# A change to a kernel

A Trainium2 kernel in raw Bass. Each change is traced through the code before it is run; then its result is given, and at the end why.

## The inputs

From the reference program:

~~~python
D_MODEL = 1024
BATCH = 1
SEQ = 256
DEPTH = 2
FOX_HEADS = 8
FOX_HEAD_DIM = 64
FOX_W = FOX_HEADS * FOX_HEAD_DIM
FORGET_BIAS_MEAN = 3.0
FORGET_W_SCALE = 0.1
RET_HEADS = 8
RET_QK_DIM = 64
RET_V_DIM = 128
RET_QK_W = RET_HEADS * RET_QK_DIM
RET_V_W = RET_HEADS * RET_V_DIM
RET_CHUNK = 128
MLA_HEADS = 8
MLA_Q_RANK = 384
MLA_KV_RANK = 256
MLA_NOPE_DIM = 64
MLA_ROPE_DIM = 32
MLA_V_DIM = 64
MLA_QK_DIM = MLA_NOPE_DIM + MLA_ROPE_DIM
MLA_V_W = MLA_HEADS * MLA_V_DIM
N_BRANCHES = 3
Q_BLOCK = 128
ROPE_THETA = 10000.0
RMS_EPS = 1e-6
D_FF = 3584
N_EXPERTS = 8
TOP_K = 2
N_DENSE = (DEPTH + 1) // 2
N_MOE = DEPTH // 2
IN_SPLITS = (FOX_W, FOX_W, FOX_W, FOX_HEADS,
             RET_QK_W, RET_QK_W, RET_V_W, RET_V_W,
             MLA_Q_RANK, MLA_KV_RANK, MLA_ROPE_DIM,
             N_BRANCHES * D_MODEL)
D_IN = 3 * FOX_W + FOX_HEADS + 2 * RET_QK_W + 2 * RET_V_W + MLA_Q_RANK + MLA_KV_RANK + MLA_ROPE_DIM + N_BRANCHES * D_MODEL
~~~

The reference program's inputs, by name, type and shape:

~~~text
x: float32 [1, 256, 1024]
norm_mix_w: float32 [2, 1024]
w_in: float32 [2, 1024, 8360]
fox_f_bias: float32 [2, 8]
ret_gn_w: float32 [2, 1024]
mla_q_norm_w: float32 [2, 384]
mla_kv_norm_w: float32 [2, 256]
mla_w_uq: float32 [2, 384, 768]
mla_w_uk: float32 [2, 256, 512]
mla_w_uv: float32 [2, 256, 512]
w_br_fox: float32 [2, 512, 1024]
w_br_ret: float32 [2, 1024, 1024]
w_br_mla: float32 [2, 512, 1024]
w_out: float32 [2, 1024, 1024]
norm_ffn_w: float32 [2, 1024]
dense_w_gate: float32 [1, 1024, 3584]
dense_w_up: float32 [1, 1024, 3584]
dense_w_down: float32 [1, 3584, 1024]
moe_w_router: float32 [1, 1024, 8]
moe_w_gate: float32 [1, 8, 1024, 3584]
moe_w_up: float32 [1, 8, 1024, 3584]
moe_w_down: float32 [1, 8, 3584, 1024]
final_norm_w: float32 [1024]
~~~

## The kernel

This version passes the check below. Parts that the changes do not touch are left out, as marked.

~~~python
from contextlib import ExitStack
import numpy as np
import concourse.bass as bass
from concourse import mybir
F32 = mybir.dt.float32
F32R = mybir.dt.float32r
I32 = mybir.dt.int32
ALU = mybir.AluOpType
ACT = mybir.ActivationFunctionType
AX = mybir.AxisListType
P = 128
D = 1024
SEQ = 256
# ... lines 14 to 16 left out
RET_K, RET_V = 64, 128
# ... lines 18 to 20 left out
D_FF = 3584
N_EXPERTS = 8
EPS = 1e-6
THETA = 10000.0
NB = SEQ // P
KC = D // P
# ... lines 27 to 35 left out
CONST_PARTS = dict(ident=P, causal=2 * P, cum=2 * P, decay=HEADS * 2 * P, ret_cos=NB * RET_K,
                   ret_sin=NB * RET_K, mla_cos=NB * ROPE, mla_sin=NB * ROPE, iota=P,
                   before=N_EXPERTS * N_EXPERTS)
# ... lines 39 to 45 left out
PARAM_AT = dict(mix=0, ffn=DEPTH * KC, gn=2 * DEPTH * KC, qn=3 * DEPTH * KC,
# ... lines 47 to 70 left out
MIX_RING = 4
FFN_RING = 6
PAIR_RING = 3
AHEAD = 2
FT = 512
N_FT = D_FF // FT
DENSE_STEP = 6
N_DENSE_TURNS = D_FF // 256 // 2
EXPERT_G = 6 * N_FT
# ... lines 80 to 88 left out
    def side(what, k=0):
# ... lines 90 to 157 left out
class Tiles:
    def __init__(self):
        self.number, self.act, self.dve = {}, [], []
        a = d = 0
        for layer in range(DEPTH):
            for step in PLAN:
                if step[0] == "turn" or (step[0] == "granule" and step[2] == 0):
                    self.number[layer, step[1]] = len(self.act)
                    by_act, by_dve = takers(step[1])
# ... lines 167 to 169 left out
TILES = Tiles()
# ... lines 171 to 181 left out
def right_in(step):
    if step[1] == "cumulate":
        yield "cumulate", 0
    elif step[1] == "softmax" and 1 <= step[2] < 17 or step[1] == "retention" and step[2]:
# ... lines 186 to 189 left out
def use_of_6(layer, what, k):
    return USE_OF_6[layer, what, k]
def use_of_7(layer, what, k):
    return USE_OF_7[layer, what, k]
def turn_count(layer, tile):
    return TURNS[layer, tile] + 1
# ... lines 196 to 204 stand in the diff
G_DENSE = MIX_G
G_MOE = G_MIX[1] + MIX_G
N_GRANULES = G_MOE + 2 * N_EXPERTS * EXPERT_G
class Stream:
    def __init__(self):
        self.slot, self.loads, self.before = [], [], []
        loads, last = [0] * FFN_RING, [None] * FFN_RING
        for g in range(N_GRANULES):
            if g < G_DENSE:
                s = g % MIX_RING
            elif g < G_MIX[1]:
# ... lines 216 to 225 left out
STREAM = Stream()
# ... lines 227 to 234 left out
EXPERT_ORDER = expert_order()
def build(nc, x, norm_mix_w, w_in, fox_f_bias, ret_gn_w, mla_q_norm_w, mla_kv_norm_w, mla_w_uq,
# ... lines 237 to 240 left out
    def sb(name, shape, dtype=F32):
        return ctx.enter_context(nc.sbuf_tensor(name, shape, dtype))
    def sem(name):
        return ctx.enter_context(nc.semaphore(name))
    with ctx:
        x_sb = sb("x_sb", [P, NB, D])
# ... lines 247 to 270 left out
        K = 1024
# ... lines 272 to 308 left out
        forget = sb("forget", [P, 4, NB, HEADS])
        bn = sb("bn", [P, HEADS, NB, 6])
        ret_stat = sb("ret_stat", [P, NB, HEADS, 2])
        ret_dev = sb("ret_dev", [P, NB, HEADS])
        prob_T = sb("prob_T", [P, 2, 384])
        raw_high = at("X", ARENA - 4 * GCOLS * 2, "raw_high", [P, FFN_RING - MIX_RING, GCOLS])
        d_silu = at("X", 0, "d_silu", [P, 2, 512])
        d_act = at("X", 4 * K, "d_act", [P, 2, 512])
        d_act_hi = at("X", 8 * K, "d_act_hi", [P, 2, 512], F32R)
        d_act_lo = at("X", 12 * K, "d_act_lo", [P, 2, 512], F32R)
# ... lines 319 to 325 stand in the diff
        xg_lo = at("X", 34 * K, "xg_lo", [P, KC, P], F32R)
        e_silu = at("X", 38 * K, "e_silu", [P, 2, FT])
        e_act = at("X", 42 * K, "e_act", [P, 2, FT])
        e_actT_hi = at("X", 46 * K, "e_actT_hi", [P, 2, 4, P], F32R)
        e_actT_lo = at("X", 50 * K, "e_actT_lo", [P, 2, 4, P], F32R)
        y_hi = at("X", 54 * K, "y_hi", [P, D], F32R)
        y_lo = at("X", 58 * K, "y_lo", [P, D], F32R)
        assert 62 * K <= ARENA - 4 * GCOLS * 2
        rt = at("X", 46 * K, "rt", [P, 6, NB, N_EXPERTS])
        pairs = at("X", 50 * K, "pairs", [P, 2, NB, N_EXPERTS, N_EXPERTS])
# ... lines 336 to 342 stand in the diff
            "consts_in", "small_in", "x_in", "rows_in", "final_in"))
        raw_in = [sem(f"raw_in{i}") for i in range(FFN_RING)]
        hi_split, lo_split = sem("hi_split"), sem("lo_split")
        granule_used = sem("granule_used")
        act_step, dve_step = sem("act_step"), sem("dve_step")
        params_turned, params_ready = sem("params_turned"), sem("params_ready")
        zeroed = sem("zeroed")
        router_hi_ready, router_lo_ready = sem("router_hi_ready"), sem("router_lo_ready")
        tile_act, tile_dve = sem("tile_act"), sem("tile_dve")
        turned_ready = sem("turned_ready")
        source_ready = sem("source_ready")
        deviation = sem("deviation")
        logits_abs, log_terms, forget_ready = sem("logits_abs"), sem("log_terms"), sem("forget_ready")
        scores_ready, scores_taken = sem("scores_ready"), sem("scores_taken")
# ... lines 357 to 371 stand in the diff
        stored = sem("stored")
        def const(name, *dims):
            v = cst[:, CONST_AT[name]:CONST_AT[name] + CONST_PARTS[name]]
            if len(dims) == 1:
                v = v.rearrange("p (a b) -> p a b", a=dims[0])
            return v
        ident = const("ident")
# ... lines 379 to 381 left out
        iota = const("iota")
        def channel_weights(what, layer, n):
            first = PARAM_AT[what] + layer * n
# ... lines 385 to 403 left out
            if tile.startswith("gate"):
# ... lines 405 to 413 left out
        GRANULE = {}
# ... lines 415 to 427 left out
        def expert_granule(p, e):
            what, i, half = EXPERT_ORDER[p]
            if what == "down":
                rows = slice(FT * i + 256 * half, FT * i + 256 * (half + 1))
                return 2, D, moe_w_down[0, e, rows, :].rearrange("(k p) c -> p k c", p=P)
            w = moe_w_gate if what == "gate" else moe_w_up
            return 4, FT, w[0, e, 512 * half:512 * (half + 1), FT * i:FT * (i + 1)].rearrange(
                "(k p) c -> p k c", p=P)
# ... lines 436 to 442 left out
        SOURCES = 8
# ... lines 444 to 459 left out
        def token_dst(tile, b):
            if tile == "ff":
                return forget[:, 0, b, :], HEADS
            if tile[:2] in ("uq", "rv"):
                n, buffer = int(tile[2]), mq[:, b].rearrange("p h d -> p (h d)") if tile[:2] == "uq" else rv[:, b]
                cols = 384 if tile[:2] == "uq" else 512
# ... lines 466 to 470 left out
        def turn_sources(tile):
# ... lines 472 to 474 left out
            else:
                if tile[:-1] in ("norm", "ffn", "oretT"):
                    src, first, n = (o_ret if tile[:-1] == "oretT" else normed), 4 * int(tile[-1]), 4
                elif tile[:-1] == "mergedT":
                    src, first, n = merged[int(tile[-1])], 0, 4
                else:
                    src, first, n = dict(cqT=(cq, 0, 3), ckvT=(ckvkr, 0, 2), rqT=(rq, 0, 4), rkT=(rk, 0, 4))[tile]
# ... lines 482 to 484 left out
        def turn_target(layer, tile):
# ... lines 486 to 492 left out
            first = 4 * int(tile[-1])
            weights = channel_weights(what, layer, KC)[first:first + 4] if what else None
            return hT_hi, hT_lo, weights, first, 4
        def plain_target(tile):
            if tile[:3] in ("mqT", "mkT"):
                first = 4 * int(tile[3])
# ... lines 499 to 502 left out
        def _(sp):
            sp.dma_start(cst[:], consts).then_inc(consts_in, 16)
            sp.dma_start(x_sb[:], x.rearrange("a (b p) d -> p (a b) d", p=P)).then_inc(x_in, 16)
            at_row = 0
            for w in (norm_mix_w, norm_ffn_w, ret_gn_w, mla_q_norm_w, mla_kv_norm_w):
                rows = w.rearrange("l (c p) -> (l c) p", p=P)
                n = rows.shape[0]
                sp.dma_start(params[at_row:at_row + n, :], rows).then_inc(small_in, 16)
                at_row += n
            sp.dma_start(forget_bias[:].rearrange("p l h -> p (l h)"),
                         fox_f_bias.rearrange("l h -> (l h)").partition_broadcast(P)).then_inc(small_in, 16)
            sp.dma_start(router_raw[:], moe_w_router[0].rearrange("(k p) e -> p k e", p=P)).then_inc(small_in, 16)
            def load(g, granule, loaded_before=None):
                s = STREAM.slot[g]
                n, cols, source = granule
                sp.dma_start(raw_slot(s)[:, 0:n * cols].rearrange("p (k c) -> p k c", k=n),
                             source).then_inc(raw_in[s], 16)
            def mixer(layer):
                for g in range(G_MIX[layer], G_MIX[layer] + MIX_G):
                    if STREAM.before[g] is not None:
                        sp.wait_ge(lo_split, STREAM.before[g] + 1)
                    load(g, GRANULE[g])
            mixer(0)
            for p in range(DENSE_STEP):
                if p < MIX_RING:
                    sp.wait_ge(lo_split, STREAM.before[G_DENSE + p] + 1)
                else:
                    sp.wait_ge(source_ready, SOURCES)
                load(G_DENSE + p, dense_granule(p, 0))
            with sp.Fori(1, N_DENSE_TURNS) as turn:
                for p in range(DENSE_STEP):
# ... lines 534 to 559 stand in the diff
            sp.dma_start(out.rearrange("a (b p) d -> p (a b) d", p=P), result[:]).then_inc(stored, 16)
            sp.wait_ge(stored, 16)
        @block.tensor
        def _(pe):
            mm = nc.tensor.matmul
            def three(dst, sides, moving, start, stop):
                mm(dst, sides[0], moving[0], start=start, stop=False)
                mm(dst, sides[0], moving[1], start=False, stop=False)
                return mm(dst, sides[1], moving[0], start=False, stop=stop)
            def split_arrived(g):
                pe.wait_ge(hi_split, g + 1)
                pe.wait_ge(lo_split, g + 1)
# ... lines 572 to 584 left out
            def granule(layer, g, tile, j, last):
                bank = 2 * (TILES.number[layer, tile] % 2)
                hi, lo, ready = operand(tile)
                n, cols, _ = GRANULE[g]
# ... lines 589 to 606 left out
                else:
                    for b in range(NB):
                        for k in range(n):
                            kk = 4 * j + k
# ... lines 611 to 613 left out
            def turn(layer, tile):
# ... lines 615 to 617 left out
                else:
                    pe.wait_ge(source_ready, SOURCES * layer + SOURCE_OF[tile])
                bank = 2 * (TILES.number[layer, tile] % 2)
# ... lines 621 to 685 left out
            def retention_values(layer, r):
# ... lines 687 to 694 left out
                mm(ps[:, 7, P:2 * P], pt[:, 2 * P:3 * P], rv[:, 1, vh], start=False, stop=True).then_inc(right_ready, 1)
            def side(layer, what, k):
                if what == "cumulate":
# ... lines 698 to 703 left out
                    mm(ps[:, 7, P:2 * P], log_f[:, 1], cum[:, 0:P], start=False, stop=True).then_inc(right_ready, 1)
# ... lines 705 to 728 left out
            nc.tensor.transpose(ps[:, 4, 0:N_PARAM], params[:], ident[0:N_PARAM, 0:N_PARAM]).then_inc(params_turned, 1)
# ... lines 730 to 735 left out
            with pe.Fori(0, N_DENSE_TURNS) as turn_no:
                g0 = turn_no * DENSE_STEP
                for p in range(DENSE_STEP):
                    g = G_DENSE + p
                    pe.wait_ge(hi_split, g0 + g + 1)
                    pe.wait_ge(lo_split, g0 + g + 1)
# ... lines 742 to 751 left out
                    else:
# ... lines 753 to 755 left out
                        for c in range(2):
                            for b in range(NB):
                                for n in range(2):
                                    tok = slice(SEQ * c + P * b, SEQ * c + P * (b + 1))
# ... lines 760 to 771 left out
            for b in range(NB):
                dst = ps[:, 4, N_EXPERTS * b:N_EXPERTS * (b + 1)]
                for k in range(KC):
                    tok = slice(P * b, P * (b + 1))
                    three(dst, (hT_hi[:, k, tok], hT_lo[:, k, tok]), (router_hi[:, k], router_lo[:, k]), k == 0, False)
                    i = mm(dst, hT_lo[:, k, tok], router_lo[:, k], start=False, stop=k == KC - 1)
            i.then_inc(logits_ready, 1)
            pe.wait_ge(chosen_ready, 1)
            chosen = [rt[:, CHOSEN, b] for b in range(NB)]
            own, whole = cum[:, 0:P], cum[:, P:2 * P]
            E8 = N_EXPERTS
            mm(ps[:, 5, 0:E8], own, chosen[0], start=True, stop=True)
            mm(ps[:, 5, E8:2 * E8], whole, chosen[0], start=True, stop=False)
# ... lines 785 to 832 stand in the diff
                                          (wh[:, c, cols], wl[:, c, cols]), i == 0 and f == 0,
                                          i == N_FT - 1 and f == 3)
                    else:
# ... lines 836 to 864 stand in the diff
            steps = [0]
            def then(i):
                steps[0] += 1
                i.then_inc(act_step, 1)
                act.wait_ge(act_step, steps[0])
            def split(g, turn=0, loads=0, used=0):
                s = STREAM.slot[g]
                act.wait_ge(raw_in[s], turn * (16 * loads) + 16 * STREAM.loads[g])
                if g >= PAIR_RING:
                    act.wait_ge(granule_used, turn * used + (g - PAIR_RING + 1))
                n = width(g)
                af(w_hi[:, g % PAIR_RING, 0:n], raw_slot(s)[:, 0:n], ACT.Copy).then_inc(hi_split, 1)
# ... lines 877 to 887 left out
            def take(layer, tile, g):
                bank = 2 * (TILES.number[layer, tile] % 2)
# ... lines 890 to 901 left out
                elif tile.startswith("gate"):
                    i = af(gates[gate_slot(tile)][:], ps[:, bank:bank + 2, :], ACT.Sigmoid)
                else:
                    dst, cols = token_dst(tile, 0)
                    i = af(dst, ps[:, bank, 0:cols], ACT.Copy)
                i.then_inc(tile_act, 1)
            def turned_tile(layer, tile):
                act.wait_ge(turned_ready, turn_count(layer, tile))
                bank = 2 * (TILES.number[layer, tile] % 2)
                hi, _, weights, first, n = turn_target(layer, tile)
# ... lines 912 to 922 left out
            def heads_split(layer, u):
                act.wait_ge(heads_ready, 4 * layer + u + 1)
                hi = ofoxT_hi if u < 2 else omlaT_hi
                af(hi[:, 2 * (u % 2):2 * (u % 2) + 2], ps[:, 4 + u % 2].rearrange("p (c t) -> p c t", c=2),
                   ACT.Copy).then_inc(heads_act, 1)
            def side(layer, what, k):
                if what in ("norm_mix", "norm_ffn"):
                    if what == "norm_mix" and layer == 0:
                        act.wait_ge(x_in, 16)
                    elif what == "norm_mix":
                        act.wait_ge(x_summed, 1)
# ... lines 934 to 936 left out
                elif what == "forget":
                    act.wait_ge(logits_abs, layer + 1)
                    then(af(forget[:, 2], forget[:, 1], ACT.Exp, scale=-1.0))
                    af(forget[:, 3], forget[:, 2], ACT.Ln, bias=1.0).then_inc(log_terms, 1)
# ... lines 941 to 947 left out
                elif what == "cumulate":
                    act.wait_ge(right_ready, use_of_7(layer, "cumulate", 0) + 1)
                    af(cum_T[:], ps[:, 7, 0:SEQ], ACT.Copy).then_inc(right_act, 1)
                elif what == "softmax":
                    if k < 16:
                        n = 16 * layer + k
                        act.wait_ge(row_max_ready, n + 1)
                        for b in range(NB):
                            cols = slice(P * b, P * b + P * (b + 1))
# ... lines 957 to 960 left out
                    if 1 <= k < 17:
                        act.wait_ge(right_ready, use_of_7(layer, "softmax", k - 1) + 1)
                        af(prob_T[:, (k - 1) % 2], ps[:, 7, 0:384], ACT.Copy).then_inc(right_act, 1)
                    if k >= 2 and (k - 2) % 4 == 3:
                        heads_split(layer, (k - 2) // 4)
                elif what == "retention" and k:
                    act.wait_ge(right_ready, use_of_7(layer, "retention", k - 1) + 1)
                    af(o_ret[:, :, RET_V * (k - 1):RET_V * k], ps[:, 7, 0:SEQ].rearrange("p (b e) -> p b e", b=NB),
                       ACT.Copy).then_inc(right_act, 1)
                elif what == "ret_norm":
                    act.wait_ge(ret_var_ready, HEADS * (layer + 1))
                    af(ret_dev[:], ret_stat[:, :, :, 1], ACT.Sqrt, bias=eps_col[:]).then_inc(ret_dev_ready, 1)
            def mixer(layer):
                g = G_MIX[layer]
                if layer == 0:
                    for first in range(AHEAD):
# ... lines 977 to 984 stand in the diff
                    elif step[0] == "turn":
                        turned_tile(layer, step[1])
                    else:
                        side(layer, *step[1:])
            act.wait_ge(zeroed, 1)
            act.wait_ge(small_in, 16 * 7)
            af(router_hi[:], router_raw[:], ACT.Copy).then_inc(router_hi_ready, 1)
            act.wait_ge(params_turned, 1)
            af(param_T[:], ps[:, 4, 0:N_PARAM], ACT.Copy).then_inc(params_ready, 1)
            act.wait_ge(params_ready, 1)
            mixer(0)
            with act.Fori(0, N_DENSE_TURNS) as turn_no:
                def silu(i):
                    act.wait_ge(granule_used, turn_no * DENSE_STEP + (G_DENSE + 2 * i + 1))
                    af(d_silu[:, i], ps[:, 2 * i, :], ACT.Silu).then_inc(d_silu_ready, 1)
                def hi_part(i):
                    act.wait_ge(d_act_ready, turn_no * 2 + (i + 3))
                    af(d_act_hi[:, i], d_act[:, i], ACT.Copy).then_inc(d_hi_ready, 1)
# ... lines 1003 to 1010 left out
                        hi_part(1)
            mixer(1)
            act.wait_ge(h_wide_ready, 1)
            af(h_hi[:], normed[:], ACT.Copy).then_inc(h_hi_ready, 1)
            act.wait_ge(logit_max_ready, 1)
# ... lines 1016 to 1052 stand in the diff
            last.then_inc(final_sq, 1)
            act.wait_ge(final_sq, 1)
            af(stat[:, 16:16 + NB], stat[:, 0:NB], ACT.Sqrt, bias=eps_col[:], scale=1.0 / D).then_inc(deviation, 1)
        @block.vector
        def _(dve):
            v = nc.vector
# ... lines 1059 to 1063 left out
            def split(g, turn=0, loads=0, used=0):
                s = STREAM.slot[g]
                dve.wait_ge(hi_split, turn * used + (g + 1))
                n = width(g)
                v.tensor_tensor(w_lo[:, g % PAIR_RING, 0:n], raw_slot(s)[:, 0:n],
                                w_hi.bitcast(F32)[:, g % PAIR_RING, 0:n], ALU.subtract).then_inc(lo_split, 1)
# ... lines 1070 to 1076 left out
            def take(layer, tile, g):
                bank = 2 * (TILES.number[layer, tile] % 2)
# ... lines 1079 to 1088 left out
                elif tile[:-1] in ("fox", "ret", "mla"):
                    branch, half = ("fox", "ret", "mla").index(tile[:-1]), int(tile[-1])
                    gate = f"gate{branch}{half}"
# ... lines 1092 to 1099 left out
                elif tile[:-1] == "out":
                    cols = slice(512 * int(tile[-1]), 512 * (int(tile[-1]) + 1))
                    i = v.tensor_tensor(x_sb[:, :, cols], x_sb[:, :, cols], ps[:, bank:bank + 2, :], ALU.add)
                else:
                    dst, cols = token_dst(tile, 1)
                    i = v.tensor_copy(dst, ps[:, bank + 1, 0:cols])
                i.then_inc(tile_dve, 1)
            def turned_tile(layer, tile):
                bank = 2 * (TILES.number[layer, tile] % 2)
                hi, lo, weights, first, n = turn_target(layer, tile)
# ... lines 1110 to 1138 left out
            def side(layer, what, k):
                if what in ("norm_mix", "norm_ffn"):
# ... lines 1141 to 1143 left out
                    i.then_inc(source_ready, 1)
                elif what == "forget":
# ... lines 1146 to 1150 left out
                    v.scalar_tensor_tensor(az, z, -1.0, z, ALU.mult, ALU.max).then_inc(logits_abs, 1)
                elif what == "latent_norm":
# ... lines 1153 to 1161 left out
                    i.then_inc(source_ready, 1)
                elif what == "cumulate":
                    dve.wait_ge(right_act, use_of_7(layer, "cumulate", 0) + 1)
                    v.tensor_scalar(neg_cum_T[:], cum_T[:], -1.0, None, ALU.mult).then_inc(neg_cum_ready, 1)
                elif what == "mla_rope_q":
                    tile_act_done(layer, "uq1")
                    dve.wait_ge(tile_dve, TILES.dve[TILES.number[layer, "uq1"]])
                    rope(mq[:, :, :, NOPE:], ROPE // 2, const("mla_cos"), const("mla_sin")).then_inc(source_ready, 1)
                elif what == "mla_make_k":
# ... lines 1171 to 1173 left out
                    v.tensor_copy(mk[:, :, :, NOPE:], kr.broadcast_to([P, NB, HEADS, ROPE])).then_inc(source_ready, 1)
                elif what in ("ret_rope_q", "ret_rope_k"):
# ... lines 1176 to 1178 left out
                    rope(t[:], RET_K // 2, const("ret_cos"), const("ret_sin")).then_inc(source_ready, 1)
                elif what == "softmax":
                    if k < 16:
# ... lines 1182 to 1186 left out
                        for b in range(NB):
                            cols = slice(P * b, P * b + P * (b + 1))
# ... lines 1189 to 1194 left out
                        v.tensor_scalar(stat[:, at_neg:at_neg + 2], stat[:, mx:mx + 2], -1.0, None,
                                        ALU.mult).then_inc(row_max_ready, 1)
                    if k < 16:
# ... lines 1198 to 1201 left out
                        for b in range(NB):
                            cols = slice(P * b, P * b + P * (b + 1))
# ... lines 1204 to 1224 left out
                elif what == "ret_norm":
                    dve.wait_ge(ret_dev_ready, layer + 1)
                    then(v.reciprocal(ret_dev[:], ret_dev[:]))
                    for b in range(NB):
                        for r in range(HEADS):
                            cols = slice(RET_V * r, RET_V * (r + 1))
                            i = v.tensor_scalar(o_ret[:, b, cols], o_ret[:, b, cols], ret_stat[:, b, r, 0:1],
                                                ret_dev[:, b, r:r + 1], ALU.subtract, ALU.mult)
                    then(i)
                    tile_act_done(layer, "rg1")
                    v.tensor_tensor(o_ret[:], o_ret[:], rg[:], ALU.mult).then_inc(source_ready, 1)
            def mixer(layer):
                g = G_MIX[layer]
                if layer == 0:
                    for first in range(AHEAD):
# ... lines 1240 to 1247 stand in the diff
                    elif step[0] == "turn":
                        turned_tile(layer, step[1])
                    else:
                        side(layer, *step[1:])
            v.memset(eps_col[:], EPS)
            v.memset(stat[:], 0.0)
# ... lines 1254 to 1259 left out
            with dve.Fori(0, N_DENSE_TURNS) as turn_no:
                def multiply(i):
                    dve.wait_ge(granule_used, turn_no * DENSE_STEP + (G_DENSE + 2 * i + 2))
                    dve.wait_ge(d_silu_ready, turn_no * 2 + (i + 1))
                    v.tensor_tensor(d_act[:, i], d_silu[:, i], ps[:, 2 * i + 1, :], ALU.mult).then_inc(d_act_ready, 1)
# ... lines 1265 to 1267 left out
                for p in range(DENSE_STEP):
                    split(G_DENSE + p + AHEAD, turn_no, 1, DENSE_STEP)
# ... lines 1270 to 1273 left out
                    if p == 3:
                        multiply(1)
                    if p == 4:
                        lo_part(1)
            dve.wait_ge(d_summed, 1)
            v.tensor_tensor(x_sb[:].rearrange("p b (n c) -> p (b n) c", n=2),
# ... lines 1280 to 1285 stand in the diff
                            ALU.mult).then_inc(h_wide_ready, 1)
            dve.wait_ge(h_hi_ready, 1)
            v.tensor_tensor(h_lo[:], normed[:], h_hi.bitcast(F32)[:], ALU.subtract).then_inc(h_lo_ready, 1)
            logits = rt[:, LOGITS]
            dve.wait_ge(logits_ready, 1)
            then(v.tensor_copy(logits, ps[:, 4, 0:NB * N_EXPERTS].rearrange("p (b e) -> p b e", b=NB)))
            then(v.tensor_reduce(stat[:, 42:44], logits, AX.X, ALU.max))
            v.tensor_scalar(stat[:, 44:46], stat[:, 42:44], -1.0, None, ALU.mult).then_inc(logit_max_ready, 1)
            full = [P, NB, N_EXPERTS, N_EXPERTS]
            other = logits.unsqueeze(2).broadcast_to(full)
            this = logits.unsqueeze(3).broadcast_to(full)
            before = const("before").rearrange("p (i j) -> p i j", i=N_EXPERTS)
# ... lines 1298 to 1306 left out
            then(v.tensor_reduce(stat[:, 52:54], rt[:, WEIGHTS], AX.X, ALU.add))
            then(v.reciprocal(stat[:, 54:56], stat[:, 52:54]))
            then(v.tensor_tensor(rt[:, WEIGHTS], rt[:, WEIGHTS],
                                 stat[:, 54:56].unsqueeze(2).broadcast_to([P, NB, N_EXPERTS]), ALU.mult))
            dve.wait_ge(ranks_ready, 1)
            then(v.tensor_tensor(rt[:, RANKS], rt[:, CHOSEN],
                                 ps[:, 5, 0:NB * N_EXPERTS].rearrange("p (b e) -> p b e", b=NB), ALU.mult))
            for half in range(2):
                dst = route[:, N_EXPERTS * half:N_EXPERTS * (half + 1)]
                v.tensor_scalar(dst[:, :, 0:2], rt[:, RANKS].rearrange("p b e -> p e b"), -1.0 - P * half, None, ALU.add)
                v.tensor_copy(dst[:, :, 2:4], rt[:, WEIGHTS].rearrange("p b e -> p e b"))
# ... lines 1318 to 1371 stand in the diff
            for b in range(NB):
                i = v.scalar_tensor_tensor(result[:, b], x_sb[:, b], stat[:, 24 + b:25 + b], final_row[:],
                                           ALU.mult, ALU.mult)
            i.then_inc(final_in, 1)
_INS = ["x", "norm_mix_w", "w_in", "fox_f_bias", "ret_gn_w", "mla_q_norm_w", "mla_kv_norm_w", "mla_w_uq",
        "mla_w_uk", "mla_w_uv", "w_br_fox", "w_br_ret", "w_br_mla", "w_out", "norm_ffn_w", "dense_w_gate",
# ... lines 1378 to 1396 left out
~~~

## The check

Each version is built for the chip and then run in the instruction-level simulator with its race detector on. The run must end, and the outputs must be finite and agree with the reference within bounds. A version can fail by a data race, a semaphore race, a deadlock, NaN or inf, wrong values, a read of memory that it has not written, or a refusal by the build. The simulator fills memory that was never written with NaN and refuses most reads of bytes that still belong to an earlier tile.

## Change 1, to the kernel above

~~~diff
--- before.py
+++ after.py
@@ -196,9 +196,14 @@
 def gate_slot(tile):
     branch, half = int(tile[4]), int(tile[5])
     return (branch + 3 * half) % 5
-MISC_USES = 1 + N_FT + 4
+N_PARTS = 4
+MISC_USES = N_PARTS + 1 + N_FT
 MISC_ACT = 1 + N_FT
-MISC_DVE = N_FT + 4
+MISC_DVE = N_PARTS + N_FT
+def misc_taken(u, E, half):
+    a = max(u - N_PARTS + 1, 0)
+    d = u + 1 if u < N_PARTS else u
+    return E * MISC_ACT + (1 + a), E * MISC_DVE + (1 + max(d, 0) + N_PARTS * half)
 LOGITS, EXPS, CHOSEN, BEATEN, WEIGHTS, RANKS = range(6)
 MIX_G = sum(s[0] == "granule" for s in PLAN)
 G_MIX = [0, MIX_G + N_DENSE_TURNS * DENSE_STEP]
@@ -319,7 +324,7 @@
         h_hi = at("X", 8 * K, "h_hi", [P, NB, D], F32R)
         h_lo = at("X", 16 * K, "h_lo", [P, NB, D], F32R)
         ffn_w_row = at("X", 24 * K, "ffn_w_row", [P, D])
-        route = sb("route", [P, 16, 4])
+        route = sb("route", [P, 2 * N_EXPERTS + 1, 4])
         onehot = at("X", 28 * K, "onehot", [P, NB, P], F32R)
         onehot_T = at("X", 29 * K, "onehot_T", [P, SEQ], F32R)
         xg_hi = at("X", 30 * K, "xg_hi", [P, KC, P], F32R)
@@ -336,7 +341,8 @@
         final_row = at("X", 0, "final_row", [P, D])
         result = at("X", 8 * K, "result", [P, NB, D])
         final_scratch = at("X", 16 * K, "final_scratch", [P, NB, D])
-        here = sb("here", [P, 4])
+        ranks_next = sb("ranks_next", [P, NB])
+        weights_here = sb("weights_here", [P, NB])
         most = sb("most", [P, 1], I32)
         ps = ctx.enter_context(nc.psum_tensor("ps", [P, 8, 512], F32))
         consts_in, small_in, x_in, rows_in, final_in = (sem(n) for n in (
@@ -357,15 +363,16 @@
         row_max_ready, prob_exp, prob_ready = sem("row_max_ready"), sem("prob_exp"), sem("prob_ready")
         right_ready, right_act, neg_cum_ready = sem("right_ready"), sem("right_act"), sem("neg_cum_ready")
         heads_ready, heads_act, heads_dve = sem("heads_ready"), sem("heads_act"), sem("heads_dve")
-        x_summed, here_ready, final_sq = sem("x_summed"), sem("here_ready"), sem("final_sq")
+        x_summed, final_sq = sem("x_summed"), sem("final_sq")
+        ranks_copied, weights_copied = sem("ranks_copied"), sem("weights_copied")
         ret_var_ready, ret_dev_ready = sem("ret_var_ready"), sem("ret_dev_ready")
         h_wide_ready, h_hi_ready, h_lo_ready = sem("h_wide_ready"), sem("h_hi_ready"), sem("h_lo_ready")
         d_opened, d_silu_ready, d_act_ready = sem("d_opened"), sem("d_silu_ready"), sem("d_act_ready")
         d_hi_ready, d_lo_ready, d_summed = sem("d_hi_ready"), sem("d_lo_ready"), sem("d_summed")
         logits_ready, logit_max_ready, logit_exp = sem("logits_ready"), sem("logit_max_ready"), sem("logit_exp")
         chosen_ready, ranks_ready, route_ready = sem("chosen_ready"), sem("ranks_ready"), sem("route_ready")
-        onehot_ready, gathered, xg_hi_ready, xg_lo_ready = (sem(n) for n in (
-            "onehot_ready", "gathered", "xg_hi_ready", "xg_lo_ready"))
+        onehot_ready, gathered_hi, gathered_lo, xg_hi_ready, xg_lo_ready = (sem(n) for n in (
+            "onehot_ready", "gathered_hi", "gathered_lo", "xg_hi_ready", "xg_lo_ready"))
         e_silu_ready, e_act_ready = sem("e_silu_ready"), sem("e_act_ready")
         misc_ready, misc_act, misc_dve = sem("misc_ready"), sem("misc_act"), sem("misc_dve")
         y_hi_ready, y_lo_ready = sem("y_hi_ready"), sem("y_lo_ready")
@@ -534,26 +541,33 @@
                     sp.wait_ge(lo_split, G_DENSE + p + 1 - DENSE_STEP + turn * DENSE_STEP)
                     load(G_DENSE + p, dense_granule(p, turn))
             mixer(1)
-            def expert_loads(e, E, first=False):
+            def expert_load(p, e, E):
+                sp.wait_ge(lo_split, E * EXPERT_G + (G_MOE + p + 1 - FFN_RING))
+                load(G_MOE + p, expert_granule(p % EXPERT_G, e))
+            for p in range(EXPERT_G):
+                if p < MIX_RING:
+                    sp.wait_ge(lo_split, STREAM.before[G_MOE + p] + 1)
+                    load(G_MOE + p, expert_granule(p, 0))
+                elif p < FFN_RING:
+                    if p == MIX_RING:
+                        sp.wait_ge(source_ready, 2 * SOURCES)
+                        sp.dma_start(ffn_w_row[:], norm_ffn_w[1].partition_broadcast(P)).then_inc(rows_in, 16)
+                    load(G_MOE + p, expert_granule(p, 0))
+                else:
+                    expert_load(p, 0, 0)
+            with sp.Fori(1, N_EXPERTS) as e:
                 for p in range(EXPERT_G):
-                    g = G_MOE + p
-                    if first and p < MIX_RING:
-                        sp.wait_ge(lo_split, STREAM.before[g] + 1)
-                    elif first and p < FFN_RING:
-                        if p == MIX_RING:
-                            sp.wait_ge(source_ready, 2 * SOURCES)
-                            sp.dma_start(ffn_w_row[:], norm_ffn_w[1].partition_broadcast(P)).then_inc(rows_in, 16)
-                    else:
-                        sp.wait_ge(lo_split, g + 1 - FFN_RING + E * EXPERT_G)
-                    load(g, expert_granule(p, e))
-            expert_loads(0, 0, first=True)
-            with sp.Fori(1, N_EXPERTS) as e:
-                expert_loads(e, e)
+                    expert_load(p, e, e)
+            for p in range(AHEAD):
+                expert_load(p, 0, N_EXPERTS)
             sp.wait_ge(route_ready, 1)
             many = sp.value_load(most[0:1, 0:1], min_val=0, max_val=SEQ)
             with sp.If(many > P):
-                with sp.Fori(0, N_EXPERTS) as e:
-                    expert_loads(e, e + N_EXPERTS)
+                with sp.Fori(0, N_EXPERTS - 1) as e:
+                    for p in range(AHEAD, EXPERT_G + AHEAD):
+                        expert_load(p, e if p < EXPERT_G else e + 1, e + N_EXPERTS)
+                for p in range(AHEAD, EXPERT_G + AHEAD):
+                    expert_load(p, N_EXPERTS - 1 if p < EXPERT_G else 0, 2 * N_EXPERTS - 1)
             sp.wait_ge(final_in, 1)
             sp.dma_start(final_row[:], final_norm_w.partition_broadcast(P)).then_inc(rows_in, 16)
             sp.wait_ge(final_in, 2)
@@ -785,48 +799,56 @@
             mm(ps[:, 5, E8:2 * E8], own, chosen[1], start=False, stop=True)
             mm(ps[:, 5, 2 * E8:3 * E8], whole, chosen[0], start=True, stop=False)
             mm(ps[:, 5, 2 * E8:3 * E8], whole, chosen[1], start=False, stop=True).then_inc(ranks_ready, 1)
-            def expert(E):
-                uses = [0]
-                def misc_bank():
-                    u = uses[0]
-                    uses[0] += 1
-                    pe.wait_ge(misc_act, E * MISC_ACT + (1 + min(max(u - 1, 0), MISC_ACT)))
-                    pe.wait_ge(misc_dve, E * MISC_DVE + (1 + max(u - 2, 0)))
-                    return 6 + u % 2
+            def misc_bank(u, E, half):
+                by_act, by_dve = misc_taken(u - 2, E, half)
+                pe.wait_ge(misc_act, by_act)
+                pe.wait_ge(misc_dve, by_dve)
+                return 6 + u % 2
+            def gather(E, part):
                 pe.wait_ge(onehot_ready, E + 1)
-                bank = misc_bank()
-                for b in range(NB):
-                    i = nc.tensor.transpose(ps[:, bank, P * b:P * (b + 1)], onehot.bitcast(F32)[:, b], ident)
-                i.then_inc(misc_ready, 1)
-                for part, h in enumerate((h_hi, h_lo)):
-                    for k in range(KC):
-                        for b in range(NB):
-                            i = mm(ps[:, 2 * part + k // 4, P * (k % 4):P * (k % 4 + 1)],
-                                   h[:, b, P * k:P * (k + 1)], onehot[:, b], start=b == 0, stop=b == NB - 1)
-                i.then_inc(gathered, 1)
-                pe.wait_ge(xg_hi_ready, E + 1)
-                pe.wait_ge(xg_lo_ready, E + 1)
+                if part == 1:
+                    pe.wait_ge(xg_hi_ready, E + 1)
+                for k in range(KC):
+                    for b in range(NB):
+                        i = mm(ps[:, 2 + k // 4, P * (k % 4):P * (k % 4 + 1)],
+                               (h_hi, h_lo)[part][:, b, P * k:P * (k + 1)], onehot[:, b],
+                               start=b == 0, stop=b == NB - 1)
+                i.then_inc((gathered_hi, gathered_lo)[part], 1)
+            def scatter(E, half):
+                pe.wait_ge(y_hi_ready, E + 1)
+                pe.wait_ge(y_lo_ready, E + 1)
+                for u in range(N_PARTS):
+                    b, n = u // 2, u % 2
+                    bank = misc_bank(u, E, half)
+                    cols = slice(512 * n, 512 * (n + 1))
+                    tok = slice(P * b, P * (b + 1))
+                    mm(ps[:, bank, :], onehot_T[:, tok], y_hi[:, cols], start=True, stop=False)
+                    mm(ps[:, bank, :], onehot_T[:, tok], y_lo[:, cols], start=False, stop=True).then_inc(misc_ready, 1)
+            def expert(E, half):
                 def turn_act(i):
                     pe.wait_ge(e_act_ready, E * N_FT + (i + 1))
-                    bank = misc_bank()
+                    bank = misc_bank(N_PARTS + 1 + i, E, half)
                     for c in range(4):
                         t = nc.tensor.transpose(ps[:, bank, P * c:P * (c + 1)], e_act[:, i % 2, P * c:P * (c + 1)], ident)
                     t.then_inc(misc_ready, 1)
-                for p, (what, i, half) in enumerate(EXPERT_ORDER):
+                pe.wait_ge(xg_lo_ready, E + 1)
+                for p, (what, i, part) in enumerate(EXPERT_ORDER):
                     g = G_MOE + p
-                    if what == "gate" and half == 0 and i >= 2:
+                    if what == "gate" and part == 0 and i >= 2:
                         pe.wait_ge(e_act_ready, E * N_FT + (i - 1))
-                    if what == "down" and half == 0:
+                    if what == "down" and part == 0:
                         if i == N_FT - 1:
                             turn_act(i)
-                        pe.wait_ge(misc_act, E * MISC_ACT + (1 + i + 2))
-                        pe.wait_ge(misc_dve, E * MISC_DVE + (1 + i + 1))
+                            gather(E + 1, 1)
+                        by_act, by_dve = misc_taken(N_PARTS + 1 + i, E, half)
+                        pe.wait_ge(misc_act, by_act)
+                        pe.wait_ge(misc_dve, by_dve)
                     pe.wait_ge(hi_split, E * EXPERT_G + (g + 1))
                     pe.wait_ge(lo_split, E * EXPERT_G + (g + 1))
                     if what == "down":
                         wh, wl = w_parts(g, D)
                         for c in range(2):
-                            f = 2 * half + c
+                            f = 2 * part + c
                             for n in range(2):
                                 cols = slice(512 * n, 512 * (n + 1))
                                 m = three(ps[:, 4 + n, :], (e_actT_hi[:, i % 2, f], e_actT_lo[:, i % 2, f]),
@@ -836,29 +858,34 @@
                         bank = 2 * (i % 2) + (what == "up")
                         wh, wl = w_parts(g, FT)
                         for k in range(4):
-                            kk = 4 * half + k
+                            kk = 4 * part + k
                             m = three(ps[:, bank, :], (xg_hi[:, kk], xg_lo[:, kk]), (wh[:, k], wl[:, k]),
                                       kk == 0, kk == KC - 1)
                     m.then_inc(granule_used, 1)
-                    if what == "gate" and half == 1 and i >= 1:
-                        turn_act(i - 1)
-                pe.wait_ge(y_hi_ready, E + 1)
-                pe.wait_ge(y_lo_ready, E + 1)
-                for b in range(NB):
-                    for n in range(2):
-                        bank = misc_bank()
-                        cols = slice(512 * n, 512 * (n + 1))
-                        tok = slice(P * b, P * (b + 1))
-                        mm(ps[:, bank, :], onehot_T[:, tok], y_hi[:, cols], start=True, stop=False)
-                        mm(ps[:, bank, :], onehot_T[:, tok], y_lo[:, cols], start=False, stop=True).then_inc(misc_ready, 1)
+                    if what == "gate" and part == 1:
+                        if i == 0:
+                            scatter(E, half)
+                        else:
+                            turn_act(i - 1)
+                    if what == "up" and part == 1 and i == 0:
+                        bank = misc_bank(N_PARTS, E, half)
+                        for b in range(NB):
+                            t = nc.tensor.transpose(ps[:, bank, P * b:P * (b + 1)], onehot.bitcast(F32)[:, b], ident)
+                        t.then_inc(misc_ready, 1)
+                    if what == "up" and part == 1 and i == N_FT - 1:
+                        pe.wait_ge(e_act_ready, E * N_FT + (N_FT - 1))
+                        gather(E + 1, 0)
+            def expert_pass(half):
+                with pe.Fori(0, N_EXPERTS) as e:
+                    expert(e + N_EXPERTS * half if half else e, half)
+                scatter(N_EXPERTS * (half + 1), half)
             pe.wait_ge(h_lo_ready, 1)
-            with pe.Fori(0, N_EXPERTS) as e:
-                expert(e)
-            pe.wait_ge(route_ready, 1)
+            gather(0, 0)
+            gather(0, 1)
+            expert_pass(0)
             many = pe.value_load(most[0:1, 0:1], min_val=0, max_val=SEQ)
             with pe.If(many > P):
-                with pe.Fori(0, N_EXPERTS) as e:
-                    expert(e + N_EXPERTS)
+                expert_pass(1)
         @block.scalar
         def _(act):
             af = nc.scalar.activation
@@ -977,8 +1004,7 @@
                         split(first)
                 for step in PLAN:
                     if step[0] == "granule":
-                        if g + AHEAD < G_MOE:
-                            split(g + AHEAD)
+                        split(g + AHEAD)
                         if step[3]:
                             take(layer, step[1], g)
                         g += 1
@@ -1016,37 +1042,41 @@
             for b in range(NB):
                 i = af(rt[:, EXPS, b], rt[:, LOGITS, b], ACT.Exp, bias=stat[:, 44 + b:45 + b])
             i.then_inc(logit_exp, 1)
-            def expert(E):
+            def gathered_part(E):
+                act.wait_ge(gathered_hi, E + 1)
+                af(xg_hi[:].rearrange("p (a k) t -> p a (k t)", a=2), ps[:, 2:4, :], ACT.Copy).then_inc(xg_hi_ready, 1)
+            def expert(E, half):
+                uses = E * MISC_USES + (N_PARTS * half + 1)
                 def turned_hi(i):
-                    act.wait_ge(misc_ready, E * MISC_USES + (i + 2))
-                    af(e_actT_hi[:, i % 2].rearrange("p a b -> p (a b)"), ps[:, 6 + (i + 1) % 2, :],
+                    u = N_PARTS + 1 + i
+                    act.wait_ge(misc_ready, uses + u)
+                    af(e_actT_hi[:, i % 2].rearrange("p a b -> p (a b)"), ps[:, 6 + u % 2, :],
                        ACT.Copy).then_inc(misc_act, 1)
-                for p in range(AHEAD):
-                    split(G_MOE + p, E, EXPERT_G // FFN_RING, EXPERT_G)
-                act.wait_ge(misc_ready, E * MISC_USES + 1)
-                af(onehot_T[:], ps[:, 6, 0:SEQ], ACT.Copy).then_inc(misc_act, 1)
-                act.wait_ge(gathered, E + 1)
-                af(xg_hi[:].rearrange("p (a k) t -> p a (k t)", a=2), ps[:, 0:2, :], ACT.Copy).then_inc(xg_hi_ready, 1)
-                for p, (what, i, half) in enumerate(EXPERT_ORDER):
-                    if p + AHEAD < EXPERT_G:
-                        split(G_MOE + p + AHEAD, E, EXPERT_G // FFN_RING, EXPERT_G)
-                    if what == "gate" and half == 1:
+                for p, (what, i, part) in enumerate(EXPERT_ORDER):
+                    split(G_MOE + p + AHEAD, E, EXPERT_G // FFN_RING, EXPERT_G)
+                    if what == "gate" and part == 1:
                         act.wait_ge(granule_used, E * EXPERT_G + (G_MOE + p + 1))
                         af(e_silu[:, i % 2], ps[:, 2 * (i % 2), :], ACT.Silu).then_inc(e_silu_ready, 1)
                         if i >= 1:
                             turned_hi(i - 1)
-                    if what == "down" and half == 1 and i == N_FT - 2:
+                    if what == "up" and part == 1 and i == 0:
+                        act.wait_ge(misc_ready, uses + N_PARTS)
+                        af(onehot_T[:], ps[:, 6 + N_PARTS % 2, 0:SEQ], ACT.Copy).then_inc(misc_act, 1)
+                    if what == "up" and part == 1 and i == N_FT - 1:
+                        gathered_part(E + 1)
+                    if what == "down" and part == 1 and i == N_FT - 2:
                         turned_hi(N_FT - 1)
                 act.wait_ge(granule_used, E * EXPERT_G + (G_MOE + EXPERT_G))
                 af(y_hi[:].rearrange("p (a c) -> p a c", a=2), ps[:, 4:6, :], ACT.Copy).then_inc(y_hi_ready, 1)
             act.sem_inc(misc_act, 1)
+            gathered_part(0)
             with act.Fori(0, N_EXPERTS) as e:
-                expert(e)
+                expert(e, 0)
             act.wait_ge(route_ready, 1)
             many = act.value_load(most[0:1, 0:1], min_val=0, max_val=SEQ)
             with act.If(many > P):
                 with act.Fori(0, N_EXPERTS) as e:
-                    expert(e + N_EXPERTS)
+                    expert(e + N_EXPERTS, 1)
             act.wait_ge(final_in, 1)
             for b in range(NB):
                 last = af(final_scratch[:, b], x_sb[:, b], ACT.Square, accum_out=stat[:, b:b + 1])
@@ -1240,8 +1270,7 @@
                         split(first)
                 for step in PLAN:
                     if step[0] == "granule":
-                        if g + AHEAD < G_MOE:
-                            split(g + AHEAD)
+                        split(g + AHEAD)
                         if step[3]:
                             take(layer, step[1], g)
                         g += 1
@@ -1280,6 +1309,10 @@
                             x_sb[:].rearrange("p b (n c) -> p (b n) c", n=2), ps[:, 4:8, :], ALU.add).then_inc(x_summed, 1)
             dve.wait_ge(x_summed, 1)
             mixer(1)
+            v.memset(onehot_T.bitcast(F32)[:], 0.0)
+            v.memset(y_hi.bitcast(F32)[:], 0.0).then_inc(y_hi_ready, 1)
+            v.memset(y_lo.bitcast(F32)[:], 0.0).then_inc(y_lo_ready, 1)
+            v.memset(route[:], -1.0)
             dve.wait_ge(rows_in, 16)
             dve.wait_ge(turned_ready, turn_count(1, "ffn1"))
             v.tensor_tensor(normed[:], normed[:], ffn_w_row[:].unsqueeze(1).broadcast_to([P, NB, D]),
@@ -1318,54 +1351,66 @@
             then(v.tensor_reduce(stat[:, 56:57], ps[:, 5, 2 * N_EXPERTS:3 * N_EXPERTS], AX.X, ALU.max))
             v.tensor_copy(most[:], stat[:, 56:57]).then_inc(route_ready, 1)
             dve.wait_ge(route_ready, 1)
-            def expert(e, E):
-                dve.wait_ge(misc_dve, E * MISC_DVE + 1)
-                v.tensor_copy(here[:].unsqueeze(1), route[:, bass.ds(E, 1), :]).then_inc(here_ready, 1)
-                dve.wait_ge(here_ready, E + 1)
+            def make_onehot(E):
+                v.tensor_copy(ranks_next[:].unsqueeze(1), route[:, bass.ds(E, 1), 0:2]).then_inc(ranks_copied, 1)
+                dve.wait_ge(ranks_copied, E + 1)
                 for b in range(NB):
-                    i = v.tensor_scalar(onehot[:, b], iota, here[:, b:b + 1], None, ALU.is_equal)
+                    i = v.tensor_scalar(onehot[:, b], iota, ranks_next[:, b:b + 1], None, ALU.is_equal)
                 i.then_inc(onehot_ready, 1)
-                for p in range(AHEAD):
-                    split(G_MOE + p, E, EXPERT_G // FFN_RING, EXPERT_G)
-                dve.wait_ge(gathered, E + 1)
+            def gathered_part(E):
+                dve.wait_ge(gathered_lo, E + 1)
                 v.tensor_copy(xg_lo[:].rearrange("p (a k) t -> p a (k t)", a=2), ps[:, 2:4, :]).then_inc(xg_lo_ready, 1)
+            def add_result(E, half):
+                dve.wait_ge(weights_copied, E + (half + 1))
+                for u in range(N_PARTS):
+                    b, cols = u // 2, slice(512 * (u % 2), 512 * (u % 2 + 1))
+                    dve.wait_ge(misc_ready, E * MISC_USES + (N_PARTS * half + 1 + u))
+                    v.scalar_tensor_tensor(x_sb[:, b, cols], ps[:, 6 + u % 2, :], weights_here[:, b:b + 1],
+                                           x_sb[:, b, cols], ALU.mult, ALU.add).then_inc(misc_dve, 1)
+            def expert(E, half):
+                uses = E * MISC_USES + (N_PARTS * half + 1)
                 def turned_lo(i):
-                    dve.wait_ge(misc_act, E * MISC_ACT + (1 + i + 2))
-                    v.tensor_tensor(e_actT_lo[:, i % 2].rearrange("p a b -> p (a b)"), ps[:, 6 + (i + 1) % 2, :],
+                    u = N_PARTS + 1 + i
+                    dve.wait_ge(misc_act, misc_taken(u, E, half)[0])
+                    v.tensor_tensor(e_actT_lo[:, i % 2].rearrange("p a b -> p (a b)"), ps[:, 6 + u % 2, :],
                                     e_actT_hi.bitcast(F32)[:, i % 2].rearrange("p a b -> p (a b)"),
                                     ALU.subtract).then_inc(misc_dve, 1)
-                for p, (what, i, half) in enumerate(EXPERT_ORDER):
-                    if p + AHEAD < EXPERT_G:
-                        split(G_MOE + p + AHEAD, E, EXPERT_G // FFN_RING, EXPERT_G)
-                    if what == "gate" and half == 1 and i >= 1:
+                for p, (what, i, part) in enumerate(EXPERT_ORDER):
+                    split(G_MOE + p + AHEAD, E, EXPERT_G // FFN_RING, EXPERT_G)
+                    if what == "gate" and part == 1 and i == 0:
+                        add_result(E, half)
+                        dve.wait_ge(misc_dve, misc_taken(N_PARTS - 1, E, half)[1])
+                        v.tensor_copy(weights_here[:].unsqueeze(1), route[:, bass.ds(E, 1), 2:4]).then_inc(weights_copied, 1)
+                    if what == "gate" and part == 1 and i >= 1:
                         turned_lo(i - 1)
-                    if what == "up" and half == 1:
+                    if what == "up" and part == 1:
                         dve.wait_ge(granule_used, E * EXPERT_G + (G_MOE + p + 1))
                         dve.wait_ge(e_silu_ready, E * N_FT + (i + 1))
                         v.tensor_tensor(e_act[:, i % 2], e_silu[:, i % 2], ps[:, 2 * (i % 2) + 1, :],
                                         ALU.mult).then_inc(e_act_ready, 1)
-                    if what == "down" and half == 1 and i == N_FT - 2:
+                    if what == "down" and part == 1 and i == 0:
+                        dve.wait_ge(misc_ready, uses + N_PARTS)
+                        make_onehot(E + 1)
+                    if what == "down" and part == 1 and i == N_FT - 2:
                         turned_lo(N_FT - 1)
-                dve.wait_ge(y_hi_ready, E + 1)
+                        gathered_part(E + 1)
+                dve.wait_ge(y_hi_ready, E + 2)
                 v.tensor_tensor(y_lo[:].rearrange("p (a c) -> p a c", a=2), ps[:, 4:6, :],
                                 y_hi.bitcast(F32)[:].rearrange("p (a c) -> p a c", a=2),
                                 ALU.subtract).then_inc(y_lo_ready, 1)
-                for b in range(NB):
-                    for n in range(2):
-                        u = 2 * b + n
-                        dve.wait_ge(misc_ready, E * MISC_USES + (9 + u))
-                        cols = slice(512 * n, 512 * (n + 1))
-                        v.scalar_tensor_tensor(x_sb[:, b, cols], ps[:, 6 + u % 2, :], here[:, 2 + b:3 + b],
-                                               x_sb[:, b, cols], ALU.mult, ALU.add).then_inc(misc_dve, 1)
+            def expert_pass(half):
+                v.memset(weights_here[:], 0.0).then_inc(weights_copied, 1)
+                with dve.Fori(0, N_EXPERTS) as e:
+                    expert(e + N_EXPERTS * half if half else e, half)
+                add_result(N_EXPERTS * (half + 1), half)
+                dve.wait_ge(misc_dve, misc_taken(N_PARTS - 1, N_EXPERTS * (half + 1), half)[1])
             dve.sem_inc(misc_dve, 1)
-            with dve.Fori(0, N_EXPERTS) as e:
-                expert(e, e)
-            dve.wait_ge(misc_dve, N_EXPERTS * MISC_DVE + 1)
+            make_onehot(0)
+            gathered_part(0)
+            expert_pass(0)
             many = dve.value_load(most[0:1, 0:1], min_val=0, max_val=SEQ)
             with dve.If(many > P):
-                with dve.Fori(0, N_EXPERTS) as e:
-                    expert(e, e + N_EXPERTS)
-                dve.wait_ge(misc_dve, 2 * N_EXPERTS * MISC_DVE + 1)
+                expert_pass(1)
             dve.sem_inc(final_in, 1)
             dve.wait_ge(rows_in, 32)
             scales(NB)
~~~

### Trace

1. Hunks in order.
- Constants: MISC_USES = 4+1+7 = 12, MISC_ACT = 8, MISC_DVE = 11; `misc_taken` added.
- `route` grows to [P, 17, 4]; `here` becomes `ranks_next` and `weights_here`, each [P, 2].
- Semaphores: `here_ready` and `gathered` go; `ranks_copied`, `weights_copied`, `gathered_hi`, `gathered_lo` come.
- sync: expert loads run AHEAD = 2 granules past each pass.
- tensor: gather uses banks 2-3 in two parts; scatter of the former expert sits after gate 0; the onehot transpose follows up 0.
- scalar and vector: splits run ahead through layer 1; `onehot_T`, `y_hi`, `y_lo`, `route` are memset; `add_result` is deferred.

2. Granules and slots. EXPERT_G = 6*7 = 42 and FFN_RING = 6, so 42 granules keep the slot phase. `expert_load` waits `lo_split >= E*42 + (G_MOE+p-5)`: load p reuses the slot of p-6, whose lo split brings exactly that count. At p = 42, E = 7 of the second pass, the `STREAM` table's indices reach G_MOE+43, below N_GRANULES = G_MOE+672. In pass one, trips 1..7 load p = 0..41, then `expert_load(p, 0, 8)` for p = 0, 1. In the If, E = 8..14 load p = 2..43, with 42 and 43 being granules 0 and 1 of expert e+1; the last loads expert 0 again. Loads match the splits `G_MOE+p+2` per trip. After the final split no load is left unread.

3. Is STREAM.loads right for p+AHEAD = 42, 43? `raw_in >= E*7*16 + 16*STREAM.loads[G_MOE+42]`; loads is cumulative by slot, so it is 7 above granule G_MOE's. That equals the next trip's count. `granule_used` for hi split of g is E*42 + g-2, met by the preceding PE granules. `w_hi[:, g % 3]`: 42 % 3 = 0, consistent.

4. The layer-1 mixer now splits G_MOE and G_MOE+1 early. Slots 0-3 come from `MIX_RING` region or first FFN slots; sync's load of p < MIX_RING waits only `STREAM.before`, not the mixer's end, so it arrives. `hi_split` counts G_MOE+2 at the pass start; trip E adds 42 splits p+2. No double split remains, because the old preamble loops were removed. The mixer's dense-turn offsets are in G numbering: N_GRANULES includes 42 dense granules, so counts line up.

5. Misc ring, E = 0, pass one. Both `misc_act` and `misc_dve` begin at 1. Uses are u = 0-3 scatter, 4 onehot, 5-11 e_act.
- u = 0: `misc_taken(-2)`: a = 0, act 1; d = -1 clamps to 0, dve 1.
- u = 2: needs u = 0 taken: d = 1, dve 2. Good.
- u = 4: needs u = 2: dve 4. u = 5: needs u = 3: dve 5, act 1.
- u = 6: needs u = 4: a = 1, act 2, dve 4. u = 7: u = 5: act 3, dve 5, where lo of i = 0 is the fifth dve increment. Initial 1+4+1 = 6 is needed; what does d give? For u = 5, d = u = 5, dve 1+5 = 6. For u = 4, d = 4, dve 5. Correct.
- u = 11: act 9, dve 12 = 1+11.
Next trip base 1+11. For u = 0 there, clamped d gives the full previous count, act 8*E+1. Bank 6 last held u = 10, bank 7 u = 11; E*12 is even, so parity holds. After pass one the extra scatter adds 4: half = 1 gives E = 8 with +4. The extra call `scatter(8, 0)` uses base 88+1, then `scatter(8, 1)` base 88+1+4. `uses` on act and dve: 12E + 4*half + 1. Consistent.

6. `misc_ready` waits. `add_result`: u-th scatter at 12E+4*half+1+u. onehot_T copy: `uses + 4` = 12E+5, the fifth. turned_hi: `uses + u`, u = 5 gives the sixth. Closed.

7. scatter before first y. `y_hi_ready >= E+1`: memsets bring 1, so E = 0 passes; trip E's copy brings E+2. DVE waits `y_hi_ready >= E+2`, right. Scatter with zeros and zero `onehot_T` adds 0 * weights 0. But y is at X 54K-62K, and `e_act...` at 42K+. At the memset, are those bytes still mixer buffers? The memset follows DVE's `mixer(1)`, and the old code wrote the same arena only after more waits: `rows_in`, `turned_ready` for ffn1, `h_hi_ready`, `logits_ready`. The new memsets run BEFORE `dve.wait_ge(turned_ready, ...)`. X also holds mixer-side buffers at unseen offsets.

8. What could be in X at 29K-30K and 54K-62K? `rt` is 46K onward: 6*2*8*4 = 384 B. `pairs` is at 50K: 2*2*8*8*4 = 1024 B, ending at 51K. So `y_hi` at 54K is clear of these. The mixer's X buffers are in omitted lines. Last mixer uses are PE's out projection reading merged operands in hT or arena, then norm_ffn on ACT and DVE, then turns. `x_sb` += out on DVE follows PE's out granules, and DVE's `turned_tile` waits for PE's later transposes. Those come after every mixer matmul, and DVE's last turned_tile(ffn1) has a wait on ACT, which waits for PE. ACT's last mixer work on arena is no later than norm_ffn. The sync load to ffn_w_row at 24K also relies on `source_ready >= 16`. An ordering therefore exists through the `out` tile takes.

9. First data at `normed`, if it is in X: h_hi is at 8K-16K, and the memsets touch 29K-30K and 54K-62K. `normed` is declared in unprinted lines; it cannot be placed here. It is read after the memset, yet the same arena positions already served `rt`, xg and y while `normed` was live only up to h_lo, so an overlap with y is possible but unprinted.

10. The dtype of the memsets: `onehot_T.bitcast(F32)[:]` writes an F32R tile's bytes. PE reads it as float32r. Other hi tiles are written through the F32R view by ACT or DVE; low-precision rounding producers are a builder concern, and zero is exactly representable. The Trainium skill does not say whether a builder needs an F32R-typed writer. `onehot.bitcast(F32)` shows the alias is in use for reads.

11. onehot_T visibility at E = 0: `y_lo_ready` increments after the onehot_T memset in DVE order. The unmarked onehot_T memset is followed by two increments; completion of an earlier DVE instruction on the strict FIFO comes earlier, since the skill says the next op does not start until the pipe empties except for input read hazards. The PE reads much later, after `onehot_ready`.

12. `route[:] = -1.0` memset, then slices [.., 0:2] and [2:4] for 0..15 written much later, after many waited steps. Slice 16 stays -1, so `make_onehot(16)` gives an all-zero onehot; gather(16) reads finite zeros.

13. gather banks. gather(E+1, 0) writes banks 2-3 after up 6 part 1. i = 6 is even, so gate/up 6 use banks 0-1; bank 2-3 last held i = 5, and `e_act_ready >= 7E+6` covers silu and multiply of i = 5. Part 1 waits `xg_hi_ready >= E+2`, so ACT has copied. ACT runs `gathered_part(E+1)` at up 6 and overwrites xg_hi after `gathered_hi`, which follows every gate/up matmul on PE. DVE's `gathered_part(E+1)` waits `gathered_lo`. Next gate i = 1 writes bank 2 after `xg_lo_ready >= E+2`. Inside `gather`, `pe.wait_ge(xg_hi_ready, E + 1)` is with argument E+1. Good. Initial banks 2-3: earlier mixer takes precede.

14. Is `onehot` safe? make_onehot(E+1) runs at down 0 part 1 on DVE after `misc_ready >= uses+4`, i.e. the fourth scatter plus offset: 12E+1+4 = 5, the onehot transpose. PE's gather reads precede it. Closed. ACT's onehot_T copy waits that same count, after all scatters read onehot_T.

15. ACT order for deadlock. EXPERT_ORDER presumably staggers down after later gates. ACT at up 6: gathered_part(E+1) needs `onehot_ready E+2` from DVE at down 0, which must come before up 6 in order; gate-first staggering with i>=2 gives this. PE at down 6: turn_act(6), then gather part 1, then a wait for turned 6. ACT does turned_hi(6) at down 5 part 1; DVE turned_lo(6) then gathered_part. Both precede the split for later granules, and PE needs down-6 splits already made two ahead: at p of down 5 part 1, split p+2 is issued before. No cycle.

16. DVE at gate 0: `add_result` waits four scatters; PE scatter u = 2 waits only dve. Splits for p+2 came first. `weights_copied`: memset gives 1, trip E makes E+2; add_result(E, 0) waits E+1. Second pass memset makes 10 and add_result(8,1) waits 8+2 = 10. The re-memset follows the misc_dve drain. `misc_taken(3, E, half)`: dve E*11+1+4+4*half, correct.

17. y_hi overwrite: ACT copies banks 4-5 at trip end, after PE's scatter at gate 0 read y. Down 0 of the next trip into banks 4-5: PE waits `misc_taken(5)`, DVE's lo turn of i = 0, which in DVE order follows y_lo of the former trip; ACT's hi likewise.

18. `most`: PE dropped its separate wait. PE reads after scatter(8, 0), whose y_lo and onehot chain follows DVE's `route_ready`; DVE waited itself. End: DVE drains misc_dve before `final_in`; PE's last gather touches only PSUM, and `xg_lo` at 34K-38K is not under final buffers 0-24K.

19. Is `final_row` or `result` (0-16K) hit by late reads of h_hi and h_lo? gather(16) or gather(8) was consumed by DVE through gathered_lo before final_in. Closed.

20. Forecast: counts close on every engine. The riskiest new access is the early memset of `y_hi`/`y_lo`, ordered by the mixer's out takes and turned tiles as far as printed; a second risk is the F32 memset under an F32R matmul. A pass is the likelier result.

Verdict before the run: it passes the check (chance of passing: 70 in 100).

### Result

The version passed the check.

## Why change 1 passed

A near version failed with a data race:

~~~text
RaceCondition: Single-core race (core 0)
READ(weights_here) without proper synchronization with prior op WRITE(weights_here) which is DVE instruction #810, but this READ is only synchronized with DVE instructions through #809.
Prior Instruction I-10102 : DVE Memset out=[dt.float32@weights_here_set:[[2, 128], [1, 2]]] mode=Const constant=0 
[cut]
~~~

From that version to this one:

~~~diff
--- before.py
+++ after.py
@@ -1362,4 +1362,5 @@
                 v.tensor_copy(xg_lo[:].rearrange("p (a k) t -> p a (k t)", a=2), ps[:, 2:4, :]).then_inc(xg_lo_ready, 1)
             def add_result(E, half):
+                dve.wait_ge(weights_copied, E + (half + 1))
                 for u in range(N_PARTS):
                     b, cols = u // 2, slice(512 * (u % 2), 512 * (u % 2 + 1))
@@ -1399,8 +1400,7 @@
                                 ALU.subtract).then_inc(y_lo_ready, 1)
             def expert_pass(half):
-                v.memset(weights_here[:], 0.0)
+                v.memset(weights_here[:], 0.0).then_inc(weights_copied, 1)
                 with dve.Fori(0, N_EXPERTS) as e:
                     expert(e + N_EXPERTS * half if half else e, half)
-                dve.wait_ge(weights_copied, N_EXPERTS * (half + 1))
                 add_result(N_EXPERTS * (half + 1), half)
                 dve.wait_ge(misc_dve, misc_taken(N_PARTS - 1, N_EXPERTS * (half + 1), half)[1])
~~~

The easiest place to break is `weights_here`, a new [P, 2] buffer written and read on one engine. `v.memset(weights_here[:], 0.0)` or the copy from `route` writes it, and `add_result` reads it as the per-partition scalar of `scalar_tensor_tensor`. The VectorE page of the Trainium skill says that the drain between Vector instructions is not a data-visibility fence, and the race detector wants such a same-engine read after a write covered by a wait or an explicit drain.

Two lines provide the wait: `.then_inc(weights_copied, 1)` on the memset, and `dve.wait_ge(weights_copied, E + (half + 1))` at the head of `add_result`. The first memset brings 1, and trip E of pass one brings the count to E+2. `add_result(8, 0)` asks for 9 and gets it. The second memset brings 10, which `add_result(8, 1)` asks for, and the last call asks for 18.

The near version lacked both lines. It waited only once per pass, after the loop, and its memset signalled nothing. Its message names the DVE Memset, instruction #810, while the read is synchronized only through #809. The reading instruction is cut off; it is likely the first `add_result`.

That page also measured that one intervening Vector instruction removes the stale read, and splits stand between memset and read. The near version's harm on a chip is therefore not shown (not run).

The trace in hindsight. Step 16 decided it; its counts recount correctly.

Step 5, "u = 6 ... dve 4" and "u = 7 ... dve 5": `misc_taken(4)` and `misc_taken(5)` give 5 and 6, as the step later says. "u = 11: act 9, dve 12" is the count after use 11; its bank wait asks for 7 and 10.

Step 2, "E = 7 of the second pass": the second pass runs E = 8 to 15.

Step 11, "except for input read hazards": the page says the drain is no visibility fence.

Step 14, "the fourth scatter": it is the fifth use, value 12E+5 in pass one.

Step 18, "PE's last gather touches only PSUM": it writes only PSUM, but it reads `onehot` and, at 8K-24K under `result` and `final_scratch`, `h_hi` and `h_lo`; the `gathered_lo` wait of step 19 orders those reads before `final_in`.

Steps 4, 7 to 9, 13 and 15 rested on left-out lines. The pass settles the arena, F32R memset and deadlock doubts for the checker only.

To carry over. When a change adds a buffer that one Vector instruction writes and a later one reads as a scalar operand, check that every writer, an initial memset included, is covered ahead of the read by a wait (on its own increment or a later Vector compute instruction's, directly or through another engine) or by an explicit drain, and recount the value for each pass.
